# A change to a kernel

A Trainium2 kernel in Tile. Each change is traced through the code before it is run; then its result is given, and at the end why.

## The inputs

From the reference program:

~~~python
D_MODEL = 1024
BATCH = 1
SEQ = 512
DEPTH = 1
N_META = 16
D_FF = 2816
D_CONV = 512
CONV_WIDTH = 31
D_SSM = 512
SSM_GROUP = 16
N_SSM_GROUPS = D_SSM // SSM_GROUP
SSM_STATE = 64
N_BRANCHES = 2
D_IN = 2 * D_CONV + D_SSM + N_BRANCHES * D_MODEL
DT_MIN = 1e-3
DT_MAX = 1e-1
EPS = 1e-6
kernel_name = "hybrid_meta_conformer_conv_s5_gated_macaron"
~~~

The reference program's inputs, by name, type and shape:

~~~text
x: float32 [1, 512, 1024]
meta_tokens: float32 [16, 1024]
ffn1_norm: float32 [1, 1024]
ffn1_w1: float32 [1, 1024, 2816]
ffn1_w3: float32 [1, 1024, 2816]
ffn1_w2: float32 [1, 2816, 1024]
mix_norm: float32 [1, 1024]
w_in: float32 [1, 1024, 3584]
b_gate: float32 [1, 2048]
conv_dw: float32 [1, 31, 512]
conv_dw_b: float32 [1, 512]
conv_ln_g: float32 [1, 512]
conv_ln_b: float32 [1, 512]
conv_proj: float32 [1, 512, 1024]
ssm_lam_re: float32 [1, 32, 64]
ssm_lam_im: float32 [1, 32, 64]
ssm_log_dt: float32 [1, 32]
ssm_b_re: float32 [1, 32, 64, 16]
ssm_b_im: float32 [1, 32, 64, 16]
ssm_c_re: float32 [1, 32, 16, 64]
ssm_c_im: float32 [1, 32, 16, 64]
ssm_d: float32 [1, 512]
ssm_w_v: float32 [1, 512, 1024]
ssm_w_g: float32 [1, 512, 1024]
w_out: float32 [1, 1024, 1024]
ffn2_norm: float32 [1, 1024]
ffn2_w1: float32 [1, 1024, 2816]
ffn2_w3: float32 [1, 1024, 2816]
ffn2_w2: float32 [1, 2816, 1024]
final_norm: float32 [1024]
~~~

## The kernel

This version passes the check below. Parts that the changes do not touch are left out, as marked.

~~~python
import math
from contextlib import ExitStack
import concourse.bass as bass
import concourse.tile as tile
from concourse import mybir
from concourse.masks import make_identity
from concourse._compat import with_exitstack
F32 = mybir.dt.float32
F32R = mybir.dt.float32r
I32 = mybir.dt.int32
AF = mybir.ActivationFunctionType
ALU = mybir.AluOpType
P = 128
NMETA = 16
S = 512
L = S + NMETA
D = 1024
KD = D // P
FF = 2816
DC = 512
KC = DC // P
CW = 31
G = 32
H = 16
T = 8
C = L // T
CM = NMETA // T
CX = C - CM
HALF = L // 2
EPS = 1e-6
MAGIC = float(1.5 * 2 ** 23)
@with_exitstack
def tile_hybrid_block(
    ctx: ExitStack, tc: tile.TileContext,
    x, meta_tokens, ffn1_norm, ffn1_w1, ffn1_w3, ffn1_w2, mix_norm, w_in, b_gate,
    conv_dw, conv_dw_b, conv_ln_g, conv_ln_b, conv_proj,
    lam_re, lam_im, log_dt, b_re, b_im, c_re, c_im, d_skip, w_v, w_g, w_out,
    ffn2_norm, ffn2_w1, ffn2_w3, ffn2_w2, final_norm, out,
):
    nc = tc.nc
    x, out = x[0], out[0]
    (ffn1_norm, ffn1_w1, ffn1_w3, ffn1_w2, mix_norm, w_in, b_gate, conv_dw, conv_dw_b,
     conv_ln_g, conv_ln_b, conv_proj, lam_re, lam_im, log_dt, b_re, b_im, c_re, c_im, d_skip,
     w_v, w_g, w_out, ffn2_norm, ffn2_w1, ffn2_w3, ffn2_w2) = (
        a[0] for a in (ffn1_norm, ffn1_w1, ffn1_w3, ffn1_w2, mix_norm, w_in, b_gate, conv_dw,
                       conv_dw_b, conv_ln_g, conv_ln_b, conv_proj, lam_re, lam_im, log_dt,
                       b_re, b_im, c_re, c_im, d_skip, w_v, w_g, w_out, ffn2_norm, ffn2_w1,
                       ffn2_w3, ffn2_w2))
    V, A, PL = nc.vector, nc.scalar, nc.gpsimd
    cst = ctx.enter_context(tc.tile_pool(name="cst", bufs=1))
    hp = ctx.enter_context(tc.tile_pool(name="hp", bufs=9))
    op = ctx.enter_context(tc.tile_pool(name="op", bufs=1))
    rawp = ctx.enter_context(tc.tile_pool(name="rawp", bufs=4))
    wsp = ctx.enter_context(tc.tile_pool(name="wsp", bufs=7))
    tp = ctx.enter_context(tc.tile_pool(name="tp", bufs=2))
    rp = ctx.enter_context(tc.tile_pool(name="rp", bufs=2))
    psp = ctx.enter_context(tc.tile_pool(name="psp", bufs=6, space=bass.MemoryType.PSUM))
    psm = ctx.enter_context(tc.tile_pool(name="psm", bufs=2, space=bass.MemoryType.PSUM))
    seq = [0]
    def nm(s):
        seq[0] += 1
        return f"{s}_{seq[0]}"
    def one():
        return psp.tile([P, 512], F32, tag="pp", name=nm("pp"))
    def two():
        return [one()[:, :HALF], one()[:, :HALF]]
    def bank():
        return psm.tile([P, 512], F32, tag="pm", name=nm("pm"))
    def tmp():
        return tp.tile([P, L], F32, tag="t", name=nm("t"), bufs=4)
    def tmp2(tag="m", bufs=2):
        return tp.tile([P, L], F32, tag=tag, name=nm(tag), bufs=bufs)
    ident = cst.tile([P, P], F32, name="ident")
    make_identity(nc, ident)
    ones = cst.tile([P, P], F32, name="ones")
    V.memset(ones, 1.0)
    mhalf = cst.tile([P, 1], F32, name="mhalf")
    V.memset(mhalf, -0.5)
    def cols(ap, n, name):
        t = cst.tile([P, n], F32, name=name)
        A.dma_start(t, ap.rearrange("(k p) -> p k", p=P))
        return t
    h = [hp.tile([P, T, C], F32, tag="h", name=f"h{k}") for k in range(KD)]
    hv = [t.rearrange("p t c -> p (t c)") for t in h]
    xh = [op.tile([P, L], F32R, tag=f"xh{k}", name=f"xh{k}") for k in range(KD)]
    xl = [op.tile([P, L], F32R, tag=f"xl{k}", name=f"xl{k}") for k in range(KD)]
    def nat(ap):
        return ap.rearrange("p (c t) -> p t c", t=T)
    def halves(n):
        return [slice(j * HALF, (j + 1) * HALF) for j in range(2)] if n == L else [slice(0, n)]
    def split(hi, lo, src):
        A.copy(hi, src)
        V.tensor_tensor(lo, src, hi.bitcast(F32), op=ALU.subtract)
    def load_w(ap, nk, ncol=P):
        raw = rawp.tile([P, 8 * P], F32, tag="raw", name=nm("raw"))
        n = nk * ncol
        nc.sync.dma_start(raw[:, :n].rearrange("p (k c) -> p k c", k=nk),
                          ap.rearrange("(k p) c -> p k c", p=P))
        hi = wsp.tile([P, 8 * P], F32R, tag="w", name=nm("whi"))
        lo = wsp.tile([P, 8 * P], F32R, tag="w", name=nm("wlo"))
        split(hi[:, :n], lo[:, :n], raw[:, :n])
        return (hi[:, :n].rearrange("p (k c) -> p k c", k=nk),
                lo[:, :n].rearrange("p (k c) -> p k c", k=nk))
    def mm3(outs, w, mov, nk, off=0):
        wh, wl = w
        for k in range(nk):
            for j, (a, lo) in enumerate(((wh, 0), (wl, 0), (wh, 1))):
                for n, o in enumerate(outs):
                    nc.tensor.matmul(o, a[:, k, off:off + P], mov(k, n, lo),
                                     start=(k == 0 and j == 0), stop=(k == nk - 1 and j == 2))
    def operand(k, src, gcol, n):
        dh, dl = xh[k][:, :n], xl[k][:, :n]
        A.activation(dh, src, AF.Copy, scale=gcol)
        V.scalar_tensor_tensor(dl, src, gcol, dh.bitcast(F32), op0=ALU.mult, op1=ALU.subtract)
    class SumSq:
        def __init__(self, n):
            self.n, self.acc = n, None
        def add(self, src, eng=None):
            n = self.n
            sq = tmp2("sqa", 1) if self.acc is None else tmp2("sq")
            A.activation(sq[:, :n], src, AF.Square)
            if self.acc is None:
                self.acc = sq
            else:
                (eng or PL).tensor_tensor(self.acc[:, :n], self.acc[:, :n], sq[:, :n], op=ALU.add)
        def rstd(self, n_mean):
            n = self.n
            nb = -(-n // P)
            ps = bank()
            rc = cst.tile([P, 2, 8], F32, tag="rc", name=nm("rc"), bufs=2)
            if n % P:
                V.memset(rc[:, 0, nb - 1:nb], 1.0)
            for b in range(nb):
                w = min(P, n - b * P)
                nc.tensor.matmul(ps[:w, b:b + 1], self.acc[:, b * P:b * P + w], ones[:, 0:1],
                                 start=True, stop=True)
            nf, w = n // P, n % P
            V.tensor_scalar(rc[:, 0, :nf], ps[:, :nf], 1.0 / n_mean, EPS, op0=ALU.mult, op1=ALU.add)
            if w:
                V.tensor_scalar(rc[:w, 0, nf:nb], ps[:w, nf:nb], 1.0 / n_mean, EPS,
                                op0=ALU.mult, op1=ALU.add)
            PL.tensor_tensor(rc[:, 1, :nb], rc[:, 0, :nb], mhalf.to_broadcast([P, nb]), op=ALU.pow)
            r = rp.tile([P, L], F32, tag="r", name=nm("r"))
            for b in range(nb):
                w = min(P, n - b * P)
                if b % 4 == 0:
                    ps = bank()
                nc.tensor.matmul(ps[:, (b % 4) * P:(b % 4) * P + w],
                                 rc[:w, 1, b:b + 1].to_broadcast([w, P]), ident[:w, :w],
                                 start=True, stop=True)
                if b % 4 == 3 or b == nb - 1:
                    lo = b // 4 * 512
                    m = b * P + w - lo
                    V.tensor_copy(r[:, lo:lo + m], ps[:, :m])
            return r
    def mov528(k, n, lo):
        return (xl if lo else xh)[k][:, n * HALF:(n + 1) * HALF]
    def mov512(k, n, lo):
        return (xl if lo else xh)[k][:, :S]
    def movx(k, n, lo):
        return (xl if lo else xh)[k].rearrange("p (t c) -> p t c", t=T)[:, :, CM:]
    def ffn_up(w1, w3, f, r, n, take, pre=None):
        cs = slice(f * P, (f + 1) * P)
        mov = mov528 if n == L else mov512
        t1, t2 = tmp()[:, :n], tmp()[:, :n]
        for t, w, i in ((t1, w1, 0), (t2, w3, 1)):
            wt = pre[i] if pre else load_w(w[:, cs], KD)
            ps = two() if n == L else [one()]
            mm3(ps, wt, mov, KD)
            for p, sl in zip(ps, halves(n)):
                V.tensor_tensor(t[:, sl], p, r[:, sl], op=ALU.mult)
            if i == 0:
                A.activation(t1, t1, AF.Silu)
        take(t2, t1)
    class Strassen:
        def __init__(self, st, n2):
            self.n2 = n2
            self.sring = st.enter_context(tc.tile_pool(name=nm("sring"), bufs=3))
            self.pring = st.enter_context(tc.tile_pool(name=nm("pring"), bufs=1))
        def moving(self, xa, xb, put):
            n0, n1 = slice(0, self.n2), slice(self.n2, 2 * self.n2)
            ta, tb = tmp2("sq")[:, :2 * self.n2], tmp2("sq")[:, :2 * self.n2]
            t1, t2, t3, t4 = ta[:, n0], ta[:, n1], tb[:, n0], tb[:, n1]
            PL.tensor_tensor(t1, xa[:, n1], xa[:, n0], op=ALU.subtract)
            PL.tensor_tensor(t2, xb[:, n1], t1, op=ALU.subtract)
            PL.tensor_tensor(t3, xb[:, n1], xa[:, n1], op=ALU.subtract)
            PL.tensor_tensor(t4, xb[:, n0], t2, op=ALU.subtract)
            for name, t in (("11", xa[:, n0]), ("21", xb[:, n0]), ("22", xb[:, n1]),
                            ("t1", t1), ("t2", t2), ("t3", t3), ("t4", t4)):
                put(name, t)
        def stationary(self, views, kc):
            raw = []
            for v in views:
                t = rawp.tile([P, 8 * P], F32, tag="raw", name=nm("raw"))
# ... lines 195 to 199 left out
            s1, s2, s3, s4 = (self.sring.tile([P, KC * P], F32, tag="s", name=nm("s"))
# ... lines 201 to 206 left out
        def product(self, a, b, name, kc):
            t = wsp.tile([P, 8 * P], F32R, tag="w", name=nm("wp"))
            t = t[:, :2 * kc * P].rearrange("p (j k c) -> p j k c", j=2, k=kc)
            split(t[:, 0], t[:, 1], a[name])
            ps = one()[:, :self.n2]
            def run(ks=range(kc)):
                for k in ks:
                    for j, (c, lo) in enumerate(((0, 0), (1, 0), (0, 1))):
                        nc.tensor.matmul(ps, t[:, c, k, :], b[name](k, lo),
                                         start=(k == 0 and j == 0), stop=(k == kc - 1 and j == 2))
                return ps
            return run
        def parts(self):
            return (self.pring.tile([P, self.n2], F32, tag=t, name=nm(t))
                    for t in ("p1", "p5", "u2", "u3"))
        def up(self, w1, w3, f, b, take):
            n2 = self.n2
            cs = slice(f * P, (f + 2) * P)
            n0, n1 = slice(0, n2), slice(n2, 2 * n2)
            act = None
            for w in (w1, w3):
                a = self.stationary([w[k * DC:(k + 1) * DC, cs].rearrange("(k p) c -> p k c", p=P)
                                     for k in range(2)], KC)
                def run(name):
                    return self.product(a, b, name, KC)()
                c0, c1 = tmp()[:, :2 * n2], tmp()[:, :2 * n2]
                p1, p5, u2, u3 = self.parts()
                c00, c01, c10, c11 = c0[:, n0], c0[:, n1], c1[:, n0], c1[:, n1]
                A.copy(p1, run("11"))
                A.copy(p5, run("t1"))
                V.tensor_tensor(c00, run("21"), p1, op=ALU.add)
                V.tensor_tensor(u2, run("t2"), p1, op=ALU.add)
                V.tensor_tensor(u3, run("t3"), u2, op=ALU.add)
                PL.tensor_tensor(c11, p5, u3, op=ALU.add)
                PL.tensor_tensor(p5, p5, u2, op=ALU.add)
                V.tensor_tensor(c10, run("t4"), u3, op=ALU.add)
                V.tensor_tensor(c01, run("22"), p5, op=ALU.add)
                if act is None:
                    A.activation(c1, c1, AF.Silu)
                    A.activation(c0, c0, AF.Silu)
                    act = c0, c1
            take(c0, act[0])
            take(c1, act[1])
        def down(self, w2, f0, nf, b, d, ho, first, eng=None):
            n2, kc = self.n2, nf // 2
            v = w2[f0 * P:(f0 + nf) * P, d * P:(d + 2) * P].rearrange(
                "(k j p) c -> j p k c", j=2, p=P)
            a = self.stationary([v[0], v[1]], kc)
            n0, n1 = slice(0, n2), slice(n2, 2 * n2)
            h00, h01, h10, h11 = ho[0][:, n0], ho[0][:, n1], ho[1][:, n0], ho[1][:, n1]
            p1, p5, u2, u3 = self.parts()
            early = {}
            if first:
                for name in ("11", "21", "t1", "t2", "t3", "22"):
                    early[name] = self.product(a, b, name, kc)
                    early[name](range(kc - 1))
            def run(name):
                if name in early:
                    return early[name](range(kc - 1, kc))
                return self.product(a, b, name, kc)()
            def add(eng, o, x):
                eng.tensor_tensor(o, x, o, op=ALU.add)
            A.copy(p1, run("11"))
            add(PL, h00, p1)
            add(V, h00, run("21"))
            A.copy(p5, run("t1"))
            V.tensor_tensor(u2, run("t2"), p1, op=ALU.add)
            eng = eng or PL
            add(eng, p5, u2)
            add(PL, h01, p5)
            ps = run("t3")
            V.tensor_tensor(u3, ps, u2, op=ALU.add)
            add(eng, h11, p5)
            add(V, h11, ps)
            add(V, h01, run("22"))
            add(V, h10, run("t4"))
            add(PL, h10, u3)
    def operands(fast, kk, src, gain, r, b):
        n = 2 * fast.n2
        xs = []
        for k in (kk, kk + KC):
            t = tmp2()[:, :n]
            V.scalar_tensor_tensor(t, src[k], gain[:, k:k + 1], r[:, :n], op0=ALU.mult, op1=ALU.mult)
            xs.append(t)
        fast.moving(*xs, lambda name, t: split(b[name](kk, 0), b[name](kk, 1), t))
    class Hidden:
        def __init__(self, slot, n, fast=None):
            self.slot, self.n, self.fast = slot, n, fast
            self.hl = []
            self.b = {}
            self.held = None
        def take(self, c, g):
            V.tensor_tensor(c, c, g, op=ALU.mult)
            self.hl.append([self.slot()[:, :self.n] for _ in range(2)])
            split(*self.hl[-1], c)
        def take_half(self, c, g):
            V.scalar_tensor_tensor(c, c, 0.5, g, op0=ALU.mult, op1=ALU.mult)
            if self.held is None:
                self.held = c
                return
            pair, self.held = (self.held, c), None
            self.fast.moving(*pair, self.put)
        def put(self, name, t):
            o = self.slot()[:, :self.n].rearrange("p (c n) -> p c n", c=2)
            split(o[:, 0], o[:, 1], t)
            self.b.setdefault(name, []).append(o)
        def moving(self):
            return {name: lambda k, lo, o=o: o[k][:, lo] for name, o in self.b.items()}
    GH = G * H
    kd = tc.dram_tile([H, G * (2 * T - 1) * H], F32, name="kd")
    kdv = kd.rearrange("h (g l k) -> h g l k", g=G, l=2 * T - 1)
    td = tc.dram_tile([P, G * P], F32, name="td")
    bd = tc.dram_tile([P, G * P], F32, name="bd")
    cd = tc.dram_tile([P, T * GH], F32, name="cd")
    ud = tc.dram_tile([DC, L], F32, name="ud")
    yd = tc.dram_tile([DC, S], F32, name="yd")
    ucol = cst.tile([P, 2, G], F32, name="ucol")
    r8 = cst.tile([P, G], F32, name="r8")
    def prepare_ssm(prep):
        sm = {}
        def small(name):
            if name not in sm:
                sm[name] = prep.tile([P, G], F32, tag="s_" + name, name="s_" + name)
            return sm[name]
        def big(tag, name):
            return prep.tile([P, GH], F32, tag=tag, name=name)
        def g3d(t):
            return t.rearrange("p (g h) -> p g h", g=G)
        sgn = small("sgn")
        V.memset(sgn[:64, 0:1], 1.0)
        V.memset(sgn[64:, 0:1], -1.0)
        sg = sgn[:, 0:1]
        nat = prep.tile([G, 3, P], F32, name="nat")
        for j in range(2):
            cs = slice(j * 64, (j + 1) * 64)
            A.dma_start(nat[:, 0, cs], lam_re)
            A.dma_start(nat[:, 1, cs], lam_im)
        ldt = prep.tile([G, 1], F32, name="ldt")
        A.dma_start(ldt, log_dt.rearrange("(g o) -> g o", o=1))
        V.memset(nat[:, 2, :], 0.0)
        V.tensor_scalar(nat[:, 2, :], nat[:, 2, :], ldt, None, op0=ALU.add)
        ps = one()
        for j in range(3):
            nc.tensor.transpose(ps[:, j * G:(j + 1) * G], nat[:, j, :], ident[:G, :G])
        lr, li, ld = small("lr"), small("li"), small("ld")
        for j, t in enumerate((lr, li, ld)):
            V.tensor_copy(t, ps[:, j * G:(j + 1) * G])
        def ts(o, i, a, op0, b=None, op1=None):
            if op1 is None:
                V.tensor_scalar(o, i, a, None, op0=op0)
            else:
                V.tensor_scalar(o, i, a, b, op0=op0, op1=op1)
        def tt(o, a, b, op):
            V.tensor_tensor(o, a, b, op=op)
        def stt(o, a, s, b, op0, op1):
            V.scalar_tensor_tensor(o, a, s, b, op0=op0, op1=op1)
        mul, add, sub = ALU.mult, ALU.add, ALU.subtract
        nn, rr, pw = small("nn"), small("rr"), small("pw")
        ii = prep.tile([P, G], I32, name="ii")
        def exp_parts(y, em):
            ts(y, y, -87.0, ALU.max, 88.0, ALU.min)
            ts(nn, y, 1.4426950408889634, mul, MAGIC, add)
            ts(nn, nn, MAGIC, sub)
            stt(rr, nn, -0.693359375, y, mul, add)
            stt(rr, nn, 2.12194440e-4, rr, mul, add)
            cf = [1.0 / math.factorial(k) for k in range(8, 0, -1)]
            ts(em, rr, cf[0], mul)
            for c in cf[1:]:
                stt(em, em, c, rr, add, mul)
            ts(ii, nn, 127.0, add, float(2 ** 23), mul)
            V.tensor_copy(pw, ii.bitcast(F32))
        dt, ex, em, th = small("dt"), small("ex"), small("em"), small("th")
        e1 = small("e1")
        exp_parts(ld, e1)
        stt(dt, e1, 1.0, pw, add, mul)
        xx = small("xx")
        tt(xx, lr, dt, mul)
        tt(th, li, dt, mul)
# ... lines 385 to 387 left out
        stt(em, pw, -1.0, em, add, add)
        ts(nn, th, 1.0 / (2 * math.pi), mul, MAGIC, add)
        ts(nn, nn, MAGIC, sub)
        stt(th, nn, -6.28125, th, mul, add)
        stt(th, nn, -1.9350051879882812e-3, th, mul, add)
        stt(th, nn, -3.0199159819567e-7, th, mul, add)
        ts(th, th, 0.5, mul)
        ts(th, th, -1.6, ALU.max, 1.6, ALU.min)
        v2, sn, cn = small("v2"), small("sn"), small("cn")
        tt(v2, th, th, mul)
        sf = [(-1) ** k / math.factorial(2 * k + 1) for k in range(7, 0, -1)]
# ... lines 399 to 406 left out
        ts(cn, cn, 1.0, add)
        cm, sy, cy = small("cm"), small("sy"), small("cy")
        tt(cm, sn, sn, mul)
        ts(cm, cm, -2.0, mul)
        stt(sy, sn, 2.0, cn, mul, mul)
        ts(cy, cm, 1.0, add)
        pr = [None] + [small(f"ar{l}") for l in range(1, T + 1)]
        pi = [None] + [small(f"ai{l}") for l in range(1, T + 1)]
        tt(pr[1], ex, cy, mul)
        tt(pi[1], ex, sy, mul)
        nr, den, fr, fi, q = small("nr"), small("den"), small("fr"), small("fi"), small("q")
        tt(nr, em, cy, mul)
        tt(nr, nr, cm, add)
        tt(den, lr, lr, mul)
        tt(q, li, li, mul)
        tt(den, den, q, add)
        V.reciprocal(den, den)
        tt(fr, nr, lr, mul)
        tt(q, pi[1], li, mul)
        tt(fr, fr, q, add)
        tt(fr, fr, den, mul)
        tt(fi, pi[1], lr, mul)
        tt(q, nr, li, mul)
        tt(fi, fi, q, sub)
        tt(fi, fi, den, mul)
        def cmul(o_r, o_i, a_r, a_i, b_r, b_i):
            tt(o_r, a_r, b_r, mul)
            tt(q, a_i, b_i, mul)
            tt(o_i, a_r, b_i, mul)
            tt(den, a_i, b_r, mul)
            tt(o_r, o_r, q, sub)
            tt(o_i, o_i, den, add)
        for l in range(2, T + 1):
            cmul(pr[l], pi[l], pr[l // 2], pi[l // 2], pr[l - l // 2], pi[l - l // 2])
        tt(r8, ex, ex, mul)
        tt(r8, r8, r8, mul)
        tt(r8, r8, r8, mul)
        ts(sy, sy, sg, mul)
        tr, ti = small("nr"), small("fr2")
        cmul(tr, ti, cy, sy, cy, sy)
        cmul(cy, sy, tr, ti, tr, ti)
        cmul(ucol[:, 0, :], ucol[:, 1, :], cy, sy, cy, sy)
        yield
        def bc(t):
            return t.unsqueeze(2).to_broadcast([P, G, H])
        pb1, pb2 = big("b1", "pb1"), big("b2", "pb2")
        bre, bim = b_re.rearrange("g p h -> p g h"), b_im.rearrange("g p h -> p g h")
        A.dma_start(g3d(pb1)[:64], bre)
        A.dma_start(g3d(pb1)[64:], bim)
        A.dma_start(g3d(pb2)[:64], bim)
        A.dma_start(g3d(pb2)[64:], bre)
        ts(pb2[:64], pb2[:64], -1.0, mul)
        t1, t2 = big("b3", "bt1"), big("b4", "bt2")
        p1, p2 = big("b5", "p1"), big("b6", "p2")
        def lin(o, s1, m1, s2, m2, op, t, eng=PL, g=slice(0, G)):
            o = (o if len(o.shape) == 3 else g3d(o))[:, g]
            eng.tensor_tensor(g3d(t)[:, g], bc(s2)[:, g], g3d(m2)[:, g], op=mul)
            eng.tensor_tensor(o, bc(s1)[:, g], g3d(m1)[:, g], op=mul)
            eng.tensor_tensor(o, o, g3d(t)[:, g], op=op)
        lin(p1, fr, pb1, fi, pb2, add, t1)
        lin(p2, fr, pb2, fi, pb1, sub, t2)
        xm = prep.tile([P, G, T, H], F32, tag="q16", name="xm")
        xg = xm.rearrange("p g l h -> p g (l h)")
        V.tensor_copy(xm[:, :, 0, :], g3d(p1))
        for l in range(1, T):
            lin(xm[:, :, l, :], pr[l], p1, pi[l], p2, add, (t1, t2)[l % 2])
        yield
        cn1, cn2 = big("b1", "cn1"), big("b2", "cn2")
        n1, n2 = (t.rearrange("p (j q) -> p j q", j=4) for t in (cn1, cn2))
        cre, cim = (a.rearrange("(j g) h p -> (g h) j p", j=4) for a in (c_re, c_im))
        A.dma_start(n1[:, :, :64], cre)
        A.dma_start(n1[:, :, 64:], cim)
        A.dma_start(n2[:, :, :64], cim)
        A.dma_start(n2[:, :, 64:], cre)
        pc1, pc2 = bank(), bank()
        for j in range(4):
            nc.tensor.transpose(pc1[:, j * P:(j + 1) * P], n1[:, j, :], ident)
            nc.tensor.transpose(pc2[:, j * P:(j + 1) * P], n2[:, j, :], ident)
        q1, q2 = big("b7", "q1"), big("b8", "q2")
        V.tensor_scalar(q1, pc1, sg, None, op0=mul)
        V.tensor_scalar(q2, pc2, -1.0, None, op0=mul)
        yield
        d0, dk = small("d0"), big("b1", "dk")
        V.memset(d0, 0.0)
        A.dma_start(d0[:H, :], d_skip.rearrange("(g h) -> h g", h=H))
        PL.tensor_tensor(g3d(dk), bc(d0), ident[:, :H].unsqueeze(1).to_broadcast([P, G, H]), op=mul)
        iq = []
        for j in range(2):
            t = prep.tile([P, 3, P + H], F32, name=f"iq{j}")
            PL.tensor_copy(t[:, :, :P], ident.unsqueeze(1).to_broadcast([P, 3, P]))
            iq.append(t)
        for g0 in range(0, G, 3):
            n = min(3, G - g0)
            ps = bank()[:, :3 * (P + H)].rearrange("p (g q) -> p g q", g=3)
            t = iq[g0 // 3 % 2]
            PL.tensor_copy(t[:, :n, P:], g3d(q1)[:, g0:g0 + n, :])
            for g in range(n):
                nc.tensor.matmul(ps[:, g, :], xg[:, g0 + g, :], t[:, g, :], start=True, stop=True)
            V.tensor_tensor(g3d(dk)[:, g0:g0 + n, :], ps[:, :n, P:], g3d(dk)[:, g0:g0 + n, :],
                            op=add)
            stg = big(("b5", "b6")[g0 // 3 % 2], nm("bst"))[:, :n * P]
            A.copy(stg.rearrange("p (g q) -> p g q", g=n), ps[:, :n, :P])
            A.dma_start(bd[:, g0 * P:(g0 + n) * P], stg)
        zero = big("b2", "zero")
        PL.memset(zero, 0.0)
        for l in range(T - 1):
            nc.sync.dma_start(kdv[:, :, l, :], g3d(zero)[:H])
        for l in range(T):
            nc.sync.dma_start(kdv[:, :, T - 1 + l, :], g3d(dk)[l * H:(l + 1) * H])
        for l in range(T):
            nc.sync.dma_start(td[l * H:(l + 1) * H].rearrange("h (g k) -> h g k", g=G),
                        kdv[:, :, l:l + T, :].rearrange("h g l k -> h g (l k)"))
        cm_ = prep.tile([P, G, T, H], F32, tag="q16", name="cmat")
        ct = [(t1, PL), (big("b5", "ct3"), V), (t2, PL)]
        for j in range(2):
            g = slice(j * G // 2, (j + 1) * G // 2)
            for l in range(T):
                t, eng = ct[l % 3]
                lin(cm_[:, :, l, :], pr[l + 1], q1, pi[l + 1], q2, add, t, eng, g)
            nc.sync.dma_start(cd[:, j * 2048:(j + 1) * 2048], cm_[:, g].rearrange("p g l h -> p (g l h)"))
        yield
    with ExitStack() as st:
        hid = st.enter_context(tc.tile_pool(name="hid1", bufs=21))
        pst = st.enter_context(ExitStack())
        prep = pst.enter_context(tc.tile_pool(name="prep", bufs=1))
        g1 = cols(ffn1_norm, KD, "g1")
        mt = rawp.tile([P, 8 * P], F32, tag="raw", name="mt")[:NMETA, :]
        A.dma_start(mt, meta_tokens)
        A.activation(tmp()[:, :1], mhalf, AF.Silu)
        xta = prep.tile([P, 4, D], F32, tag="q16", name="xta")
        up = []
        for hf, w in ((0, ffn1_w1), (1, ffn1_w3)):
            cs = slice(hf * 512, (hf + 1) * 512)
            for k in range(4):
                nc.sync.dma_start(xta[:, k, cs], x[k * P:(k + 1) * P, cs])
            up.append(load_w(w[:, :P], KD))
        ss = SumSq(L)
        for k in range(KD):
            ps, pm = one(), one()
            ds = slice(k * P, (k + 1) * P)
            for q in range(4):
                nc.tensor.transpose(ps[:, q * P:(q + 1) * P], xta[:, q, ds], ident)
            nc.tensor.transpose(pm[:, :NMETA], mt[:, ds], ident[:NMETA, :NMETA])
            cp = V.tensor_copy if k % 2 == 0 else A.copy
            cp(h[k][:, :, CM:], nat(ps))
            cp(h[k][:, :, :CM].rearrange("p t c -> p c t"),
               pm[:, :NMETA].rearrange("p (c t) -> p c t", t=T))
            operand(k, hv[k], g1[:, k:k + 1], L)
        g2 = cols(mix_norm, KD, "g2")
        g3 = cols(ffn2_norm, KD, "g3")
        bg = cols(b_gate, 2 * KD, "bg")
        dwb = cols(conv_dw_b, KC, "dwb")
        lng = cols(conv_ln_g, KC, "lng")
        lnb = cols(conv_ln_b, KC, "lnb")
        dwn = prep.tile([P, DC], F32, tag="b8", name="dwn")[:CW, :]
        A.dma_start(dwn, conv_dw)
        dwt = cst.tile([P, KC, CW], F32, name="dwt")
        ps = bank()
        for i in range(KC):
            nc.tensor.transpose(ps[:, i * CW:(i + 1) * CW], dwn[:, i * P:(i + 1) * P],
                                ident[:CW, :CW])
        V.tensor_copy(dwt.rearrange("p k w -> p (k w)"), ps[:, :KC * CW])
        for k in range(KD):
            ss.add(hv[k])
        r = ss.rstd(D)
        ssm_steps = prepare_ssm(prep)
        ssn = SumSq(L)
        def slot():
            return hid.tile([P, L], F32R, tag="hd", name=nm("hd"))
        def down(f0, nf, hd, k):
            w = load_w(ffn1_w2[f0 * P:(f0 + nf) * P, k * P:(k + 1) * P], nf)
            ps = two()
            mm3(ps, w, lambda q, n, lo: hd.hl[q][lo][:, n * HALF:(n + 1) * HALF], nf)
            for p, sl in zip(ps, halves(L)):
                V.scalar_tensor_tensor(hv[k][:, sl], p, 0.5, hv[k][:, sl],
                                       op0=ALU.mult, op1=ALU.add)
        hd = Hidden(slot, L)
        for f in range(8):
            ffn_up(ffn1_w1, ffn1_w3, f, r, L, hd.take, up if f == 0 else None)
            if f < 4:
                next(ssm_steps)
        pst.close()
        sop = st.enter_context(tc.tile_pool(name="sop", bufs=1))
        sums = {t: [sop.tile([P, KC, HALF], F32R, name=f"q{t}{c}") for c in "hl"]
                for t in ("t4", "t1", "t2", "t3")}
        bx = {t: lambda kk, c, o=o: o[c][:, kk, :] for t, o in sums.items()}
        for t, k0, n in (("11", 0, 0), ("21", KC, 0), ("22", KC, 1)):
            bx[t] = lambda kk, c, k0=k0, n=n: mov528(k0 + kk, n, c)
        fast = Strassen(st, HALF)
        for k in range(KD):
            if k < KC:
                operands(fast, k, hv, g1, r, bx)
            down(0, 8, hd, k)
        hd = Hidden(slot, L)
        fast.up(ffn1_w1, ffn1_w3, 8, bx, hd.take)
        for f0 in (10, 16):
            hs = Hidden(slot, L, fast)
            for f in range(f0, f0 + 6, 2):
                fast.up(ffn1_w1, ffn1_w3, f, bx, hs.take_half)
                if f == 10:
                    for k in range(KD):
                        down(8, 2, hd, k)
            for k in range(0, KD, 2):
                fast.down(ffn1_w2, f0, 6, hs.moving(), k, hv[k:k + 2], k == 0,
                          V if f0 == 16 else PL)
                if f0 == 16:
                    for d in (k, k + 1):
                        operand(d, hv[d], g2[:, d:d + 1], L)
                        ssn.add(hv[d])
        r = ssn.rstd(D)
    with ExitStack() as st:
        mx = st.enter_context(tc.tile_pool(name="mx", bufs=1))
        sp = st.enter_context(tc.tile_pool(name="sp", bufs=2))
        rx = r.rearrange("p (t c) -> p t c", t=T)[:, :, CM:]
        def win(col):
            return load_w(w_in[:, col * P:(col + 1) * P], KD)
        def t8(ap):
            return ap.rearrange("p (t c) -> p t c", t=T)
        def proj(col):
            w = win(col)
            ps = two()
            mm3(ps, w, mov528, KD)
            return ps
        def scaled(dst, ps):
            for p, sl in zip(ps, halves(L)):
                V.tensor_tensor(dst[:, sl], p, r[:, sl], op=ALU.mult)
        sa, sz, ub = {}, {}, {}
        et = []
        def ssm_tables(i):
            e = mx.tile([P, 2, 8, C], F32, tag=f"e{i}", name=f"e{i}")
            cur = sp.tile([P, 2, 8], F32, tag="cur", name=nm("cur"), bufs=1)
# ... lines 638 to 642 left out
            while m < C:
                n = min(m, C - m)
                w = tmp2("sq")
                w2 = w[:, :8 * n].rearrange("p (g c) -> p g c", g=8)
                def cb(j):
                    return cur[:, j, :].unsqueeze(2).to_broadcast([P, 8, n])
                PL.tensor_tensor(ec[:, :, m:m + n], ec[:, :, :n], cb(0), op=ALU.mult)
                PL.tensor_tensor(w2, es[:, :, :n], cb(1), op=ALU.mult)
# ... lines 651 to 655 left out
                if m < C:
                    w3 = sp.tile([P, 16], F32, tag="tw3", name=nm("tw3"), bufs=1).rearrange("p (a g) -> p a g", a=2)
# ... lines 658 to 660 left out
                    PL.tensor_tensor(cur[:, 0], cur[:, 0], w3[:, 0], op=ALU.subtract)
                    PL.tensor_scalar(cur[:, 1], w3[:, 1], 2.0, None, op0=ALU.mult)
            et.append(e)
        def ssm_in(i):
            ps = proj(8 + i)
            u = tmp2()
            scaled(u, ps)
            nc.sync.dma_start(ud[i * P:(i + 1) * P, :], u)
            ut = sp.tile([P, 8, C], F32, tag="u", name=nm("u"), bufs=4)
            for lag in range(T):
                t = T - 1 - lag
                nc.sync.dma_start(ut[lag * H:(lag + 1) * H],
                            ud[i * P:(i + 1) * P, t * C:(t + 1) * C]
                            .rearrange("(g h) c -> h g c", h=H))
            ub[i] = ut
        def swap(dst, src):
            A.dma_start(dst[:64], src[64:])
            A.dma_start(dst[64:], src[:64])
        def f2(t):
            return t.rearrange("p g c -> p (g c)")
        def smat(name):
            return sp.tile([P, 4 * P], F32, tag="smat", name=nm(name), bufs=3)
        def ssm_state(i):
            pb = [bank(), bank()]
            for j in range(2):
                g0 = i * 8 + j * 4
                bm = smat("bm")
                nc.sync.dma_start(bm, bd[:, g0 * P:(g0 + 4) * P])
                for g in range(4):
                    nc.tensor.matmul(pb[j][:, g * C:(g + 1) * C], bm[:, g * P:(g + 1) * P],
                                     ub[i][:, j * 4 + g, :], start=True, stop=True)
            a = sp.tile([P, 8, C], F32, tag="a", name=nm("a"))
            b = sp.tile([P, 8, C], F32, tag="b", name=nm("b"))
            ec, es = et[i][:, 0], et[i][:, 1]
            for j in range(2):
                A.copy(f2(a)[:, j * HALF:(j + 1) * HALF], pb[j][:, :HALF])
            swap(b, a)
            PL.tensor_tensor(a, a, ec, op=ALU.mult)
            V.tensor_tensor(b, b, es, op=ALU.mult)
            V.tensor_tensor(a, a, b, op=ALU.add)
            z = sp.tile([P, 8, C], F32, tag="a", name=nm("z"))
# ... lines 702 to 705 left out
            b = sp.tile([P, 8, C], F32, tag="b", name=nm("zb"))
            swap(b, z)
            s = sp.tile([P, 8, C + 1], F32, tag="s", name=nm("s"))
# ... lines 709 to 713 left out
        def ssm_out(i):
# ... lines 715 to 735 left out
            yy = mx.tile([P, 2, 8 * C], F32R, tag=f"e{i}", name=f"yy{i}")
# ... lines 737 to 740 left out
        def conv_in(i):
            pv, pg = proj(i), proj(KC + i)
            z = mx.tile([P, 2 * T - 1, C + 2], F32, tag=f"z{i}", name=f"z{i}")
# ... lines 744 to 752 left out
            acc[i] = mx.tile([P, S], F32, tag=f"acc{i}", name=f"acc{i}")
# ... lines 754 to 768 left out
        def some_taps(n):
            with tc.high_priority(offset=-300):
                some_taps_(n)
        def some_taps_(n):
            for _ in range(min(n, len(taps))):
                tap(*taps.pop(0))
            for _ in range(min((n + 2) // 3, len(taps3))):
                tap(*taps3.pop(0))
        def gates(us, tags):
            res = []
            for j, u in enumerate(us):
                w = win(12 + u)
                ps = one()
                mm3([ps], w, movx, KD)
                gt = mx.tile([P, S], F32, tag=tags[j], name=nm("gate"))
                V.tensor_tensor(t8(gt), t8(ps), rx, op=ALU.mult)
                A.activation(gt, gt, AF.Sigmoid, bias=bg[:, u:u + 1])
                res.append(gt)
            return res
        def w512(w, d):
            return load_w(w[:, d * P:(d + 2) * P], KC, 2 * P)
        yhl = {}
        gs = []
        def gates_s(d):
            gs.extend(gates((KD + d, KD + d + 1), (f"gs{d}", f"gs{d + 1}")))
# ... lines 794 to 836 left out
        V.tensor_tensor(sm_, acc[0], acc[1], op=ALU.add)
        V.tensor_tensor(sm_, sm_, acc[2], op=ALU.add)
        V.tensor_tensor(sm_, sm_, acc[3], op=ALU.add)
        ps = bank()
        nc.tensor.matmul(ps, ones, sm_, start=True, stop=True)
        mean = tmp2()[:, :S]
        A.mul(mean, ps, 1.0 / DC)
        sq = SumSq(S)
# ... lines 845 to 849 left out
        for i in range(KC):
            V.tensor_tensor(acc[i], acc[i], rc, op=ALU.mult)
            A.activation(acc[i], acc[i], AF.Silu, bias=lnb[:, i:i + 1], scale=lng[:, i:i + 1])
            zz = mx.tile([P, 2, S], F32R, tag=f"z{i}", name=f"zz{i}")
# ... lines 854 to 857 left out
        ml = [mx.tile([P, 2, 8 * C], F32R, tag=f"e{i}", name=f"ml{i}") for i in range(4)]
        for d in range(0, KD, 2):
# ... lines 860 to 862 left out
            for j in range(2):
# ... lines 864 to 868 left out
                m0 = mx.tile([P, S], F32R, tag=f"gs{d + j}", name=f"mh{d + j}")
# ... lines 870 to 874 left out
        for d in range(KD):
# ... lines 876 to 878 left out
            hd = hp.tile([P, T * C], F32, tag="h", name=f"hx{d}")[:, :S]
# ... lines 880 to 885 left out
    with ExitStack() as st:
        fin = st.enter_context(tc.tile_pool(name="fin", bufs=1))
        N2 = S // 2
        id2 = fin.tile([P, P], F32, name="id2")
        V.tensor_scalar(id2, ident, 2.0, None, op0=ALU.mult)
        sc = [0]
        def slot():
            q = sc[0] % 21
            sc[0] += 1
            if q < 5:
                return fin.tile([P, S], F32R, tag=f"e{q}", name=nm("hd"))
            q -= 5
            return op.tile([P, L], F32R, tag=f"x{'hl'[q % 2]}{q // 2}", name=nm("hd"))[:, :S]
        tparts = {t: [fin.tile([P, KC, N2], F32R, tag=f"q{t}{c}", name=f"q{t}{c}") for c in "hl"]
                  for t in ("11", "21", "22", "t1", "t2", "t3", "t4")}
        bx = {t: lambda kk, c, o=o: o[c][:, kk, :] for t, o in tparts.items()}
        fast = Strassen(st, N2)
        f0 = 0
# ... lines 904 to 920 left out
        gfb = fin.tile([P, D], F32, tag="q11h", name="gfb")
        A.dma_start(gfb, final_norm.rearrange("(o d) -> o d", o=1).broadcast_to([P, D]))
        wts = []
        for q in range(nf):
            raw = rawp.tile([P, 8 * P], F32, tag="raw", name=nm("raw"))
            nc.sync.dma_start(raw, ffn2_w2[(f0 + q) * P:(f0 + q + 1) * P, :])
            if q < 3:
                a = fin.tile([P, D], F32R, tag=f"qt{q + 1}h", name=f"fh{q}")
                b = fin.tile([P, D], F32R, tag=f"qt{q + 1}l", name=f"fl{q}")
            else:
                a = wsp.tile([P, 8 * P], F32R, tag="w", name=nm("whi"))
                b = wsp.tile([P, 8 * P], F32R, tag="w", name=nm("wlo"))
            split(a, b, raw)
            wts.append((a, b))
        for m in range(4):
            tk = slice(m * P, (m + 1) * P)
            ssq = fin.tile([P, 2], F32, tag="ssq", name=nm("ssq"), bufs=2)
            rs = fin.tile([P, 2], F32, tag="rs", name=nm("rs"), bufs=2)
            o = rawp.tile([P, 8 * P], F32, tag="raw", name=nm("o"))
# ... lines 940 to 959 left out
_INS = ["x", "meta_tokens", "ffn1_norm", "ffn1_w1", "ffn1_w3", "ffn1_w2", "mix_norm", "w_in",
# ... lines 961 to 963 left out
def kernel(**inputs):
# ... lines 965 to 971 left out
    for name in _INS:
        a = _np.ascontiguousarray(inputs[name])
        arrays[f"in_{name}_dram"] = a
        args.append(nc.dram_tensor(f"in_{name}_dram", a.shape, _mybir.dt.from_np(a.dtype), kind="ExternalInput").ap())
    args.append(nc.dram_tensor("out_0_dram", (1, S, D), _mybir.dt.float32, kind="ExternalOutput").ap())
# ... lines 977 to 981 left out
~~~

## The check

Each version is built for the chip and then run in the instruction-level simulator with its race detector on. The run must end, and the outputs must be finite and agree with the reference within bounds. A version can fail by a data race, a semaphore race, a deadlock, NaN or inf, wrong values, a read of memory that it has not written, or a refusal by the build. The simulator fills memory that was never written with NaN and refuses most reads of bytes that still belong to an earlier tile. Tile gives a tile its slot at its first write; tiles of one tag take their slots in the order in which the code first writes them, while other ready work may be reordered; a deadlock over slots is found when the kernel is built. The race detector takes semaphore waits and drains, with what follows from them, as order. Queue order serves between TensorE's matmuls and transposes, except in the row-tile case below; on another engine it does not order a compute instruction's write after an earlier compute instruction's read, whatever the distance. It also counts as data races, when nothing orders them, two engines on one PSUM bank and 32-partition quadrant, reads included; two matmuls from different row tiles of one tiling mode into one bank and quadrant; and two Pool instructions in which different Q7 cores both read or both write the same 16 partitions, the cores being counted from each operand's start partition. A wait on an engine's compute instruction covers its earlier compute instructions. Most reads of SBUF or PSUM bytes last written under another tensor's name are refused, padding included.

## Change 1, to the kernel above

~~~diff
--- before.py
+++ after.py
@@ -324,19 +324,23 @@
     r8 = cst.tile([P, G], F32, name="r8")
     def prepare_ssm(prep):
         sm = {}
-        def small(name):
+        scratch = prep.tile([P, 32, G], F32, tag="x4", name="scratch")
+        keep = prep.tile([P, 2 * T + 4, G], F32, name="keep")
+        def small(name, of=scratch):
             if name not in sm:
-                sm[name] = prep.tile([P, G], F32, tag="s_" + name, name="s_" + name)
-            return sm[name]
-        def big(tag, name):
-            return prep.tile([P, GH], F32, tag=tag, name=name)
+                n = sum(1 for t, _ in sm.values() if t is of)
+                sm[name] = of, n
+            t, n = sm[name]
+            return t[:, n, :]
+        def big(name):
+            return prep.tile([P, GH], F32, name=name)
         def g3d(t):
             return t.rearrange("p (g h) -> p g h", g=G)
-        sgn = small("sgn")
+        sgn = small("sgn", keep)
         V.memset(sgn[:64, 0:1], 1.0)
         V.memset(sgn[64:, 0:1], -1.0)
         sg = sgn[:, 0:1]
-        nat = prep.tile([G, 3, P], F32, name="nat")
+        nat = tmp2()[:G, :3 * P].rearrange("g (j p) -> g j p", j=3)
         for j in range(2):
             cs = slice(j * 64, (j + 1) * 64)
             A.dma_start(nat[:, 0, cs], lam_re)
@@ -410,11 +414,12 @@
         ts(cm, cm, -2.0, mul)
         stt(sy, sn, 2.0, cn, mul, mul)
         ts(cy, cm, 1.0, add)
-        pr = [None] + [small(f"ar{l}") for l in range(1, T + 1)]
-        pi = [None] + [small(f"ai{l}") for l in range(1, T + 1)]
+        pr = [None] + [small(f"ar{l}", keep) for l in range(1, T + 1)]
+        pi = [None] + [small(f"ai{l}", keep) for l in range(1, T + 1)]
         tt(pr[1], ex, cy, mul)
         tt(pi[1], ex, sy, mul)
-        nr, den, fr, fi, q = small("nr"), small("den"), small("fr"), small("fi"), small("q")
+        nr, den, q = small("nr"), small("den"), small("q")
+        fr, fi = small("fr", keep), small("fi", keep)
         tt(nr, em, cy, mul)
         tt(nr, nr, cm, add)
         tt(den, lr, lr, mul)
@@ -447,105 +452,113 @@
         cmul(cy, sy, tr, ti, tr, ti)
         cmul(ucol[:, 0, :], ucol[:, 1, :], cy, sy, cy, sy)
         yield
-        def bc(t):
-            return t.unsqueeze(2).to_broadcast([P, G, H])
-        pb1, pb2 = big("b1", "pb1"), big("b2", "pb2")
+        n1, n2 = (tmp2()[:, :4 * P].rearrange("p (j q) -> p j q", j=4) for _ in range(2))
+        cre, cim = (a.rearrange("(j g) h p -> (g h) j p", j=4) for a in (c_re, c_im))
+        A.dma_start(n1[:, :, :64], cre)
+        A.dma_start(n1[:, :, 64:], cim)
+        A.dma_start(n2[:, :, :64], cim)
+        A.dma_start(n2[:, :, 64:], cre)
+        q1, q2 = big("q1"), big("q2")
+        for o, n, m in ((q1, n1, sg), (q2, n2, -1.0)):
+            ps = one()
+            for j in range(4):
+                nc.tensor.transpose(ps[:, j * P:(j + 1) * P], n[:, j, :], ident)
+            V.tensor_scalar(o, ps, m, None, op0=mul)
+        pb1, pb2 = big("pb1"), big("pb2")
         bre, bim = b_re.rearrange("g p h -> p g h"), b_im.rearrange("g p h -> p g h")
         A.dma_start(g3d(pb1)[:64], bre)
         A.dma_start(g3d(pb1)[64:], bim)
         A.dma_start(g3d(pb2)[:64], bim)
         A.dma_start(g3d(pb2)[64:], bre)
         ts(pb2[:64], pb2[:64], -1.0, mul)
-        t1, t2 = big("b3", "bt1"), big("b4", "bt2")
-        p1, p2 = big("b5", "p1"), big("b6", "p2")
-        def lin(o, s1, m1, s2, m2, op, t, eng=PL, g=slice(0, G)):
-            o = (o if len(o.shape) == 3 else g3d(o))[:, g]
-            eng.tensor_tensor(g3d(t)[:, g], bc(s2)[:, g], g3d(m2)[:, g], op=mul)
-            eng.tensor_tensor(o, bc(s1)[:, g], g3d(m1)[:, g], op=mul)
-            eng.tensor_tensor(o, o, g3d(t)[:, g], op=op)
-        lin(p1, fr, pb1, fi, pb2, add, t1)
-        lin(p2, fr, pb2, fi, pb1, sub, t2)
-        xm = prep.tile([P, G, T, H], F32, tag="q16", name="xm")
-        xg = xm.rearrange("p g l h -> p g (l h)")
-        V.tensor_copy(xm[:, :, 0, :], g3d(p1))
-        for l in range(1, T):
-            lin(xm[:, :, l, :], pr[l], p1, pi[l], p2, add, (t1, t2)[l % 2])
-        yield
-        cn1, cn2 = big("b1", "cn1"), big("b2", "cn2")
-        n1, n2 = (t.rearrange("p (j q) -> p j q", j=4) for t in (cn1, cn2))
-        cre, cim = (a.rearrange("(j g) h p -> (g h) j p", j=4) for a in (c_re, c_im))
-        A.dma_start(n1[:, :, :64], cre)
-        A.dma_start(n1[:, :, 64:], cim)
-        A.dma_start(n2[:, :, :64], cim)
-        A.dma_start(n2[:, :, 64:], cre)
-        pc1, pc2 = bank(), bank()
-        for j in range(4):
-            nc.tensor.transpose(pc1[:, j * P:(j + 1) * P], n1[:, j, :], ident)
-            nc.tensor.transpose(pc2[:, j * P:(j + 1) * P], n2[:, j, :], ident)
-        q1, q2 = big("b7", "q1"), big("b8", "q2")
-        V.tensor_scalar(q1, pc1, sg, None, op0=mul)
-        V.tensor_scalar(q2, pc2, -1.0, None, op0=mul)
-        yield
-        d0, dk = small("d0"), big("b1", "dk")
+        Q = 8
+        def bc(t, g):
+            return t[:, g].unsqueeze(2).to_broadcast([P, Q, H])
+        def part(name):
+            return prep.tile([P, Q, H], F32, tag=name, name=nm(name))
+        d0 = small("d0", keep)
         V.memset(d0, 0.0)
         A.dma_start(d0[:H, :], d_skip.rearrange("(g h) -> h g", h=H))
-        PL.tensor_tensor(g3d(dk), bc(d0), ident[:, :H].unsqueeze(1).to_broadcast([P, G, H]), op=mul)
-        iq = []
-        for j in range(2):
-            t = prep.tile([P, 3, P + H], F32, name=f"iq{j}")
-            PL.tensor_copy(t[:, :, :P], ident.unsqueeze(1).to_broadcast([P, 3, P]))
-            iq.append(t)
-        for g0 in range(0, G, 3):
-            n = min(3, G - g0)
-            ps = bank()[:, :3 * (P + H)].rearrange("p (g q) -> p g q", g=3)
-            t = iq[g0 // 3 % 2]
-            PL.tensor_copy(t[:, :n, P:], g3d(q1)[:, g0:g0 + n, :])
-            for g in range(n):
-                nc.tensor.matmul(ps[:, g, :], xg[:, g0 + g, :], t[:, g, :], start=True, stop=True)
-            V.tensor_tensor(g3d(dk)[:, g0:g0 + n, :], ps[:, :n, P:], g3d(dk)[:, g0:g0 + n, :],
-                            op=add)
-            stg = big(("b5", "b6")[g0 // 3 % 2], nm("bst"))[:, :n * P]
-            A.copy(stg.rearrange("p (g q) -> p g q", g=n), ps[:, :n, :P])
-            A.dma_start(bd[:, g0 * P:(g0 + n) * P], stg)
-        zero = big("b2", "zero")
+        iq = prep.tile([P, 3, P + H], F32, name="iq")
+        PL.tensor_copy(iq[:, :, :P], ident.unsqueeze(1).to_broadcast([P, 3, P]))
+        def turns(o, l, m1, m2, g, t, eng=PL):
+            eng.tensor_tensor(t, bc(pi[l], g), m2, op=mul)
+            eng.tensor_tensor(o, bc(pr[l], g), m1, op=mul)
+            eng.tensor_tensor(o, o, t, op=add)
+        for j in range(G // Q):
+            yield
+            g = slice(j * Q, (j + 1) * Q)
+            p1, p2 = g3d(pb1)[:, g], g3d(pb2)[:, g]
+            t1, t2 = part("t1"), part("t2")
+            PL.tensor_tensor(t1, bc(fi, g), p2, op=mul)
+            PL.tensor_tensor(t2, bc(fi, g), p1, op=mul)
+            PL.tensor_tensor(p1, bc(fr, g), p1, op=mul)
+            PL.tensor_tensor(p2, bc(fr, g), p2, op=mul)
+            PL.tensor_tensor(p1, p1, t1, op=add)
+            PL.tensor_tensor(p2, p2, t2, op=sub)
+            xm = prep.tile([P, Q, T, H], F32, tag="x4", name=nm("xm"))
+            PL.tensor_copy(xm[:, :, 0, :], p1)
+            for l in range(1, T):
+                turns(xm[:, :, l, :], l, p1, p2, g, part(f"t{l % 2 + 1}"))
+            PL.tensor_tensor(p1, bc(d0, g), ident[:, :H].unsqueeze(1).to_broadcast([P, Q, H]),
+                             op=mul)
+            for b in range(0, Q, 3):
+                n, g0 = min(3, Q - b), j * Q + b
+                ps = bank()[:, :3 * (P + H)].rearrange("p (g q) -> p g q", g=3)
+                PL.tensor_copy(iq[:, :n, P:], g3d(q1)[:, g0:g0 + n, :])
+                for i in range(n):
+                    nc.tensor.matmul(ps[:, i, :], xm[:, b + i].rearrange("p l h -> p (l h)"),
+                                     iq[:, i, :], start=True, stop=True)
+                V.tensor_tensor(p1[:, b:b + n], ps[:, :n, P:], p1[:, b:b + n], op=add)
+                stg = tmp2()[:, :n * P]
+                A.copy(stg.rearrange("p (g q) -> p g q", g=n), ps[:, :n, :P])
+                nc.sync.dma_start(bd[:, g0 * P:(g0 + n) * P], stg)
+        zero = tmp2()[:H, :GH]
         PL.memset(zero, 0.0)
         for l in range(T - 1):
-            nc.sync.dma_start(kdv[:, :, l, :], g3d(zero)[:H])
+            nc.sync.dma_start(kdv[:, :, l, :], g3d(zero))
         for l in range(T):
-            nc.sync.dma_start(kdv[:, :, T - 1 + l, :], g3d(dk)[l * H:(l + 1) * H])
+            nc.sync.dma_start(kdv[:, :, T - 1 + l, :], g3d(pb1)[l * H:(l + 1) * H])
         for l in range(T):
             nc.sync.dma_start(td[l * H:(l + 1) * H].rearrange("h (g k) -> h g k", g=G),
-                        kdv[:, :, l:l + T, :].rearrange("h g l k -> h g (l k)"))
-        cm_ = prep.tile([P, G, T, H], F32, tag="q16", name="cmat")
-        ct = [(t1, PL), (big("b5", "ct3"), V), (t2, PL)]
-        for j in range(2):
-            g = slice(j * G // 2, (j + 1) * G // 2)
+                              kdv[:, :, l:l + T, :].rearrange("h g l k -> h g (l k)"))
+        for j in range(G // Q):
+            yield
+            g = slice(j * Q, (j + 1) * Q)
+            cm_ = prep.tile([P, Q, T, H], F32, tag="x4", name=nm("cmat"))
             for l in range(T):
-                t, eng = ct[l % 3]
-                lin(cm_[:, :, l, :], pr[l + 1], q1, pi[l + 1], q2, add, t, eng, g)
-            nc.sync.dma_start(cd[:, j * 2048:(j + 1) * 2048], cm_[:, g].rearrange("p g l h -> p (g l h)"))
+                turns(cm_[:, :, l, :], l + 1, g3d(q1)[:, g], g3d(q2)[:, g], g,
+                      part(f"t{l % 2 + 1}"))
+            nc.sync.dma_start(cd[:, j * Q * P:(j + 1) * Q * P],
+                              cm_.rearrange("p g l h -> p (g l h)"))
         yield
     with ExitStack() as st:
-        hid = st.enter_context(tc.tile_pool(name="hid1", bufs=21))
+        hid = st.enter_context(tc.tile_pool(name="hid1", bufs=1))
+        sop = st.enter_context(tc.tile_pool(name="sop", bufs=1))
+        fast = Strassen(st, HALF)
         pst = st.enter_context(ExitStack())
         prep = pst.enter_context(tc.tile_pool(name="prep", bufs=1))
         g1 = cols(ffn1_norm, KD, "g1")
         mt = rawp.tile([P, 8 * P], F32, tag="raw", name="mt")[:NMETA, :]
         A.dma_start(mt, meta_tokens)
         A.activation(tmp()[:, :1], mhalf, AF.Silu)
-        xta = prep.tile([P, 4, D], F32, tag="q16", name="xta")
+        early = 12
+        xt = {}
         up = []
         for hf, w in ((0, ffn1_w1), (1, ffn1_w3)):
             cs = slice(hf * 512, (hf + 1) * 512)
             for k in range(4):
-                nc.sync.dma_start(xta[:, k, cs], x[k * P:(k + 1) * P, cs])
+                t = hid.tile([P, L], F32, tag=f"hd{4 * hf + k}", name=nm("xt"))[:, :512]
+                nc.sync.dma_start(t, x[k * P:(k + 1) * P, cs])
+                xt[hf, k] = t
             up.append(load_w(w[:, :P], KD))
         ss = SumSq(L)
         for k in range(KD):
             ps, pm = one(), one()
             ds = slice(k * P, (k + 1) * P)
+            xs = slice(k % 4 * P, (k % 4 + 1) * P)
             for q in range(4):
-                nc.tensor.transpose(ps[:, q * P:(q + 1) * P], xta[:, q, ds], ident)
+                nc.tensor.transpose(ps[:, q * P:(q + 1) * P], xt[k // 4, q][:, xs], ident)
             nc.tensor.transpose(pm[:, :NMETA], mt[:, ds], ident[:NMETA, :NMETA])
             cp = V.tensor_copy if k % 2 == 0 else A.copy
             cp(h[k][:, :, CM:], nat(ps))
@@ -558,7 +571,7 @@
         dwb = cols(conv_dw_b, KC, "dwb")
         lng = cols(conv_ln_g, KC, "lng")
         lnb = cols(conv_ln_b, KC, "lnb")
-        dwn = prep.tile([P, DC], F32, tag="b8", name="dwn")[:CW, :]
+        dwn = tmp()[:CW, :DC]
         A.dma_start(dwn, conv_dw)
         dwt = cst.tile([P, KC, CW], F32, name="dwt")
         ps = bank()
@@ -571,8 +584,13 @@
         r = ss.rstd(D)
         ssm_steps = prepare_ssm(prep)
         ssn = SumSq(L)
+        sc = [0]
+        late = []
         def slot():
-            return hid.tile([P, L], F32R, tag="hd", name=nm("hd"))
+            q = sc[0] % (21 if late else early)
+            sc[0] += 1
+            pool = hid if q < early else late[0]
+            return pool.tile([P, L], F32R, tag=f"hd{q}", name=nm("hd"))
         def down(f0, nf, hd, k):
             w = load_w(ffn1_w2[f0 * P:(f0 + nf) * P, k * P:(k + 1) * P], nf)
             ps = two()
@@ -580,32 +598,30 @@
             for p, sl in zip(ps, halves(L)):
                 V.scalar_tensor_tensor(hv[k][:, sl], p, 0.5, hv[k][:, sl],
                                        op0=ALU.mult, op1=ALU.add)
-        hd = Hidden(slot, L)
-        for f in range(8):
-            ffn_up(ffn1_w1, ffn1_w3, f, r, L, hd.take, up if f == 0 else None)
-            if f < 4:
-                next(ssm_steps)
-        pst.close()
-        sop = st.enter_context(tc.tile_pool(name="sop", bufs=1))
         sums = {t: [sop.tile([P, KC, HALF], F32R, name=f"q{t}{c}") for c in "hl"]
                 for t in ("t4", "t1", "t2", "t3")}
         bx = {t: lambda kk, c, o=o: o[c][:, kk, :] for t, o in sums.items()}
         for t, k0, n in (("11", 0, 0), ("21", KC, 0), ("22", KC, 1)):
             bx[t] = lambda kk, c, k0=k0, n=n: mov528(k0 + kk, n, c)
-        fast = Strassen(st, HALF)
+        hd = Hidden(slot, L)
+        for f in range(4):
+            ffn_up(ffn1_w1, ffn1_w3, f, r, L, hd.take, up if f == 0 else None)
+            if f in (1, 3):
+                next(ssm_steps)
         for k in range(KD):
             if k < KC:
                 operands(fast, k, hv, g1, r, bx)
-            down(0, 8, hd, k)
-        hd = Hidden(slot, L)
-        fast.up(ffn1_w1, ffn1_w3, 8, bx, hd.take)
-        for f0 in (10, 16):
+            down(0, 4, hd, k)
+        for f0 in (4, 10, 16):
             hs = Hidden(slot, L, fast)
             for f in range(f0, f0 + 6, 2):
+                if f == 8:
+                    pst.close()
+                    late.append(st.enter_context(tc.tile_pool(name="hid2", bufs=1)))
                 fast.up(ffn1_w1, ffn1_w3, f, bx, hs.take_half)
-                if f == 10:
-                    for k in range(KD):
-                        down(8, 2, hd, k)
+                if f < 8:
+                    for _ in range(4):
+                        next(ssm_steps)
             for k in range(0, KD, 2):
                 fast.down(ffn1_w2, f0, 6, hs.moving(), k, hv[k:k + 2], k == 0,
                           V if f0 == 16 else PL)
~~~

### Trace

1. The diff, in order.
 - `small` now hands out rows of `scratch` ([P,32,G], tag "x4") or `keep` ([P,20,G]).
 - `big` loses its tag.
 - `nat` moves to `tmp2()` (tag "m", 2 bufs).
 - `fr`, `fi`, `pr`, `pi`, `d0` and `sgn` go to `keep`.
 - The B and C tables are built in quarters of Q=8 groups. They use `xm`/`cm_` on "x4", `part` tiles "t1"/"t2", one `iq`, and `stg`/`zero` on "m".
 - `hid` becomes bufs=1 with tags hd0..hd11. `sop` and `fast` open earlier.
 - x is loaded into hd0..hd7 instead of `xta`. `dwn` moves to tag "t".
 - `slot()` counts with `sc`, modulo 12 until `late` is filled, then modulo 21.
 - The schedule becomes four plain f, then Strassen groups f0 = 4, 10, 16. `pst.close()` and pool `hid2` come at f == 8.

2. `keep` has `2 * T + 4` = 20 rows. Users: sgn 1, ar1..8, ai1..8, fr, fi, d0, which is 20. Rows 0..19 are used, so it fits exactly.
 The printed `scratch` names are lr, li, ld, nn, rr, pw, dt, ex, em, th, e1, xx, v2, sn, cn, cm, sy, cy, nr, den, q and fr2: 22 of 32. The few unprinted lines of that function may add names, with ten rows spare.

3. Is a `scratch` row read after `xm` takes tag "x4"? After the first `yield`, the reads are `sg`, `fr`, `fi`, `pr`, `pi` and `d0`, all of them in `keep`. `ucol` lives in `cst` and is finished before that yield. The later tiles on "x4" (`xm` four times, `cm_` four times) are each last read inside their own quarter. Nothing is stale here.

4. Does `big(name)` without a tag make q1, q2, pb1 and pb2 share one slot? `cols` does the same thing with variable `t` in a bufs=1 pool, and g1, g2 and bg live together there, so the name decides the tag. They stay separate.

5. Yields: one after `ucol`, four in the B loop, four in the C loop, one final, making 10. Calls: f in (1,3) gives 2; f = 4 and f = 6 give 4 each; total 10. The last `next` ends after the fourth `cd` DMA, before `pst.close()` at f == 8. The generator is fully consumed.

6. Tag "m" with two buffers: `n1` and `n2` are both live, and both are read by transposes before the step's yield. `stg` is copied and stored, three per quarter. `zero` is read by seven DMAs in the same step. `operands` takes `t` twice per k and both are consumed by `moving`. At no point do more than two need to be live.

7. B arithmetic: t1 = fi·p2 and t2 = fi·p1 are read before p1 and p2 are overwritten in place. Then p1 = fr·p1 + t1 and p2 = fr·p2 − t2, matching the old `lin` pair. After `xm` is complete, p1 is reused for the D term, and `pb1` then replaces `dk` in the `kdv` stores. No GpSimd operand is in PSUM, because `iq` and `xm` are SBUF and only V and A read `ps`. This agrees with the old values.

8. x load: half hf of row block k goes to hd(4·hf+k), 512 of 528 columns. The transposes read `xt[k // 4, q][:, xs]` with xs = (k % 4)·128. For k = 5 that is half 1, columns 128..255, i.e. x columns 640..767, as `ds` says. The written columns cover the read ones.

9. Space: early phase hid 12·2112 = 25344, sop 8·4224 = 33792, sring 6144, pring 4224, prep about 17 KB; roughly 87 KB. The old second phase held 21·2112 + 33792 + 6144 + 4224 = 88512. After `hid2` (9·2112) the new total is the same 88512. Growth is nil.

10. Now the slots. Plain phase: `take` draws two slots per f, for f = 0..3, so sc = 0..7 and tags hd0..hd7 (waiting on `xt`, whose transposes are earlier). `down(0, 4, hd, k)` reads them for all eight k. hd0..hd7 are then free and sc = 8.

11. f0 = 4. `fast.up` calls `take` twice. With `take_half`, the first call is held and the second runs `moving`, which calls `put` for seven names, one slot each.
 - f = 4: sc = 8..14, mod 12 gives hd8 ("11"), hd9 ("21"), hd10, hd11, hd0, hd1 ("t2"), hd2 ("t3") in order of the names 11, 21, 22, t1, t2, t3, t4. Correcting the labels: hd10 "22", hd11 "t1", hd0 "t2", hd1 "t3", hd2 "t4".
 - f = 6: `late` is still empty, so sc = 15..21 gives hd3, hd4, hd5, hd6, hd7, hd8, hd9.

 Are f = 4's hd8 and hd9 finished by then? Their last readers are the `product` matmuls in `fast.down(ffn1_w2, f0, 6, hs.moving(), ...)`, which follows f = 8 in the code. Fourteen tiles must be live on twelve slots of bufs=1.

12. f = 8 is next: `late` is filled, the modulus is 21, and sc = 22..28 gives q = 1..7. Those are hd1, hd2 (f = 4's "t3", "t4") and hd3..hd7 (f = 6's first five). All are still unread, and `hid2` is not used in this group. So all seven f = 8 tiles wait for tiles that `fast.down` has yet to read.

13. Could reordering free them? Every product in a `down` runs k over three operands, and o[2] for each name is an f = 8 tile. Each of those waits for the release of an f = 4 or f = 6 tile, which needs its last read, in the fourth `down` (k = 6). That read needs a "pp" bank of 6, and the 21 products of the first three downs must take banks before it. None of them can finish without its o[2]. The `pring` tiles, with one buffer, block in the same way. The waiting is a closed cycle on any order.

14. Other places: `dwn` on tag "t" is read by four transposes and then freed; `down` with nf = 4 fits the raw tile. Neither matters against step 13.

15. Weighing: the numeric rewrite of the tables holds up. The slot rotation does not: f = 6 already re-requests hd8 and hd9, and f = 8 re-requests hd1..hd7, while the group's downs still need the old contents. This is independent of schedule, and Tile waits for a release instead of overwriting, so neither a race nor wrong values arises. The forecast is a slot deadlock found at build.

Verdict before the run: it deadlocks (chance of passing: 3 in 100).

### Result

The version deadlocked.

~~~text
DeadlockException: Deadlock detected!
Tile hd_346_2281 (needed by I-2282, InstTensorCopy from kernel.py::92) is waiting for a slot of tag 'hd8' of pool 'hid1' (bufs=1); all of that tag's slots are held by hd_215_1672.
Tile hd_347_2284 (needed by I-2285, InstTensorCopy from kernel.py::92) is waiting for a slot of tag 'hd9' of pool 'hid1' (bufs=1); all of that tag's slots are held by hd_216_1675.
Tile hd_439_2718 (needed by I-2719, InstTensorCopy from kernel.py::92) is waiting for a slot of tag 'hd2' of pool 'hid1' (bufs=1); all of that tag's slots are held by hd_221_1690.
Tile hd_440_2721 (needed by I-2722, InstTensorCopy from kernel.py::92) is waiting for a slot of tag 'hd3' of pool 'hid1' (bufs=1); all of that tag's slots are held by hd_341_2266.
Tile hd_438_2715 (needed by I-2716, InstTensorCopy from kernel.py::92) is waiting for a slot of tag 'hd1' of pool 'hid1' (bufs=1); all of that tag's slots are held by hd_220_1687.
Tile hd_441_2724 (needed by I-2725, InstTensorCopy from kernel.py::92) is waiting for a slot of tag 'hd4' of pool 'hid1' (bufs=1); all of that tag's slots are held by hd_342_2269.
Tile sq_437_2710 (needed by I-2713, InstTensorTensor from kernel.py::186) is waiting for a slot of tag 'sq' of pool 'tp' (bufs=2); all of that tag's slots are held by sq_340_2261, sq_436_2709.
Tile hd_442_2727 (needed by I-2728, InstTensorCopy from kernel.py::92) is waiting for a slot of tag 'hd5' of pool 'hid1' (bufs=1); all of that tag's slots are held by hd_343_2272.
Tile wp_479_2872 (needed by I-2873, InstTensorCopy from kernel.py::92) is waiting for a slot of tag 'w' of pool 'wsp' (bufs=7); all of that tag's slots are held by wp_455_2752, wp_457_2762, wp_459_2772, wp_461_2782, wp_463_2792, wp_465_2802, wp_467_2841.
Tile pp_468_2844 (needed by I-2845, InstMatmult from kernel.py::215) is waiting for a slot of tag 'pp' of pool 'psp' (bufs=6); all of that tag's slots are held by pp_456_2755, pp_458_2765, pp_460_2775, pp_462_2785, pp_464_2795, pp_466_2805.
[cut]
~~~

## Trying a fix

Steps 11 and 12 found it. The first two lines are f = 6 asking again for `hd8` and `hd9`, held by f = 4's tiles; the lines on `hd1` to `hd5` are f = 8. The `w` and `pp` waits shown follow in `down`. The message is cut.

~~~diff
--- before.py
+++ after.py
@@ -613,13 +613,14 @@
                 operands(fast, k, hv, g1, r, bx)
             down(0, 4, hd, k)
+        sc[0] = 0
         for f0 in (4, 10, 16):
             hs = Hidden(slot, L, fast)
             for f in range(f0, f0 + 6, 2):
-                if f == 8:
+                if f == 6:
                     pst.close()
                     late.append(st.enter_context(tc.tile_pool(name="hid2", bufs=1)))
                 fast.up(ffn1_w1, ffn1_w3, f, bx, hs.take_half)
-                if f < 8:
-                    for _ in range(4):
+                if f == 4:
+                    for _ in range(8):
                         next(ssm_steps)
             for k in range(0, KD, 2):
~~~

With the count reset, f = 4 takes hd0..hd6, f = 6 hd7..hd13 and f = 8 hd14..hd20: 21 distinct slots, and later groups follow in turn. The eight remaining steps end before prep closes, 2 + 8 = 10. Twelve early slots stay, since 14 would add 4224 bytes beside prep, likely too many. The space peaks do not change. The risk is a second fault in the new tables or in values, which the build error hid. Chance of passing: 82 in 100.

The patched version passed the check.

The run confirms that 21 distinct slots per group let the build finish, and that the rewritten tables pass the check; the patched version was not run on a chip. It cures the fault. It gives up two overlaps: f = 4 starts on `hd0`, which `down(0, 4, hd, k)` still reads, rather than the unused `hd8`, and all eight remaining table steps precede f = 6. No hunk was tested alone.

## Why change 1 failed

The rule, from the code: all 3 × 7 = 21 tiles of a group are live until its last `down`, so no slot may come up twice within a group. Before the change one tag "hd" with bufs=21 protected this, since any free buffer served. With one buffer per numbered tag, the index alone has to keep the 21 apart, from the count at which the group starts.

On a chip. The build stops while the instructions are being ordered, so no program exists and nothing reaches a chip.

The trace in hindsight. Steps 11 to 13 decided it, and their slot recount holds. Step 11 states f = 4's slots for the last names wrongly at first and corrects itself: hd0, hd1 and hd2 hold "t2", "t3" and "t4".

The count of ten yields in step 5 holds, and the patched version still makes ten calls, 2 + 8. Step 2 left room for names on unprinted lines. The failing build stopped before it could test the table arithmetic of step 7; the patched version keeps that code unchanged and passes.

To carry over. When one rotating tag with many buffers becomes numbered tags of one buffer each, count the tiles live until a group's last reader, compare that count with the number of tags in use, and run the index by hand through the whole group, including any point where the modulus changes.
